# FFN gate jobs: the fourth Winograd weight sum moved from GpSimd to VectorE with its own semaphore, and the "4" split re-placed in the ScalarE and VectorE sequences

A Trainium2 kernel in raw Bass, reviewed for correctness before it was run.

## The reference

~~~python
import math
import jax, jax.numpy as jnp
from jax import lax
import numpy as np
D_MODEL = 1024
BATCH = 1
SEQ = 512
DEPTH = 2
DEC_BATCH = 8
DEC_SEQ = 1
PAST_LEN = 4096
PAGE_SIZE = 128
N_MIXERS = 2
N_RET_LAYERS = (DEPTH + N_MIXERS - 1) // N_MIXERS
N_GDN_LAYERS = DEPTH // N_MIXERS
RET_HEADS = 4
RET_DK = D_MODEL // RET_HEADS
RET_DV = 2 * RET_DK
RET_IN = 2 * RET_HEADS * RET_DK + 2 * RET_HEADS * RET_DV
RET_CHUNK = 64
ROPE_BASE = 10000.0
GDN_HEADS = 8
GDN_DK = 128
GDN_DV = 128
GDN_QKV = GDN_HEADS * (2 * GDN_DK + GDN_DV)
GDN_IN = GDN_QKV + GDN_HEADS * GDN_DV + 2 * GDN_HEADS
CONV_W = 4
GDN_CHUNK = 64
D_FF = 2816
EPS = 1e-6
kernel_name = 'retention_gdn_macaron_decode_step'
def _rmsnorm(x, g):
    xf = x.astype(jnp.float32)
    y = xf * lax.rsqrt(jnp.mean(xf * xf, axis=-1, keepdims=True) + EPS)
    return (y * g.astype(jnp.float32)).astype(x.dtype)
def _swiglu(x, w_gu, w_down):
    a, b = jnp.split(x @ w_gu, 2, axis=-1)
    return (jax.nn.silu(a) * b) @ w_down
def _l2norm(x):
    return x * lax.rsqrt(jnp.sum(x * x, axis=-1, keepdims=True) + EPS)
def _rotate(x, pos):
    theta = 1.0 / (ROPE_BASE ** jnp.linspace(0.0, 1.0, x.shape[-1] // 2, dtype=jnp.float32))
    ang = pos[:, None] * theta[None, :]
    cos = jnp.cos(ang)[None, :, None, :]
    sin = jnp.sin(ang)[None, :, None, :]
    x1 = x[..., 0::2]
    x2 = x[..., 1::2]
    return jnp.stack([x1 * cos - x2 * sin, x2 * cos + x1 * sin], axis=-1).reshape(x.shape)
def _to_chunks(x, c):
    B, T = x.shape[:2]
    n = -(-T // c)
    x = jnp.pad(x, [(0, 0), (0, n * c - T)] + [(0, 0)] * (x.ndim - 2))
    x = x.reshape((B, n, c) + x.shape[2:])
    return jnp.swapaxes(x, 2, 3)
def _from_chunks(o, T):
    B, n, H, c, e = o.shape
    return jnp.swapaxes(o, 2, 3).reshape(B, n * c, H, e)[:, :T]
def _retention(h, pos0, S0, w_in, w_out):
    f32 = jnp.float32
    B, T, _ = h.shape
    qd = RET_HEADS * RET_DK
    vd = RET_HEADS * RET_DV
    q, k, v, gate = jnp.split(h @ w_in, [qd, 2 * qd, 2 * qd + vd], axis=-1)
    pos = jnp.arange(T, dtype=f32) + pos0
    q = _rotate(q.reshape(B, T, RET_HEADS, RET_DK).astype(f32), pos)
    k = _rotate(k.reshape(B, T, RET_HEADS, RET_DK).astype(f32), pos) * (RET_DK ** -0.5)
    v = v.reshape(B, T, RET_HEADS, RET_DV).astype(f32)
    log_gamma = jnp.log(1.0 - 2.0 ** (-5.0 - jnp.arange(RET_HEADS, dtype=f32)))
    a = jnp.broadcast_to(log_gamma, (B, T, RET_HEADS))
    c = min(RET_CHUNK, T)
    qc, kc, vc, ac = _to_chunks(q, c), _to_chunks(k, c), _to_chunks(v, c), _to_chunks(a, c)
    b = jnp.cumsum(ac, axis=-1)
    causal = jnp.tril(jnp.ones((c, c), dtype=bool))
    decay = jnp.exp(jnp.where(causal, b[..., :, None] - b[..., None, :], -jnp.inf))
    P = jnp.einsum('bnhid,bnhjd->bnhij', qc, kc) * decay
    intra = jnp.einsum('bnhij,bnhje->bnhie', P, vc)
    b_last = b[..., -1:]
    q_dec = qc * jnp.exp(b)[..., None]
    k_dec = kc * jnp.exp(b_last - b)[..., None]
    c_dec = jnp.exp(b_last[..., 0])
    def step(S, xs):
        qd_, kd_, v_, cd_ = xs
        inter = jnp.einsum('bhcd,bhde->bhce', qd_, S)
        S = cd_[..., None, None] * S + jnp.einsum('bhcd,bhce->bhde', kd_, v_)
        return S, inter
    xs = (jnp.moveaxis(q_dec, 1, 0), jnp.moveaxis(k_dec, 1, 0), jnp.moveaxis(vc, 1, 0), jnp.moveaxis(c_dec, 1, 0))
    S, inter = lax.scan(step, S0.astype(f32), xs)
    o = _from_chunks(intra + jnp.moveaxis(inter, 0, 1), T)
    o = o * lax.rsqrt(jnp.mean(o * o, axis=-1, keepdims=True) + EPS)
    o = o.reshape(B, T, vd) * jax.nn.silu(gate.astype(f32))
    return o.astype(h.dtype) @ w_out, S
def _gated_delta(h, conv_buf, S0, w_in, conv_w, a_log, dt_bias, norm_w, w_out):
    f32 = jnp.float32
    B, T, _ = h.shape
    H, DK, DV = GDN_HEADS, GDN_DK, GDN_DV
    qkv, z, beta_raw, a_raw = jnp.split(h @ w_in, [GDN_QKV, GDN_QKV + H * DV, GDN_QKV + H * DV + H], axis=-1)
    xp = jnp.concatenate([conv_buf.astype(qkv.dtype), qkv], axis=1)
    new_buf = xp[:, T:]
    conv = xp[:, 0:T].astype(f32) * conv_w[0].astype(f32)
    for j in range(1, CONV_W):
        conv = conv + xp[:, j:j + T].astype(f32) * conv_w[j].astype(f32)
    qkv = jax.nn.silu(conv)
    q, k, v = jnp.split(qkv, [H * DK, 2 * H * DK], axis=-1)
    q = _l2norm(q.reshape(B, T, H, DK)) * (DK ** -0.5)
    k = _l2norm(k.reshape(B, T, H, DK))
    v = v.reshape(B, T, H, DV)
    beta = jax.nn.sigmoid(beta_raw.astype(f32))
    a = -jnp.exp(a_log.astype(f32)) * jax.nn.softplus(a_raw.astype(f32) + dt_bias.astype(f32))
    c = min(GDN_CHUNK, T)
    qc, kc, vc = _to_chunks(q, c), _to_chunks(k, c), _to_chunks(v, c)
    bc, ac = _to_chunks(beta, c), _to_chunks(a, c)
    b = jnp.cumsum(ac, axis=-1)
    diff = b[..., :, None] - b[..., None, :]
    strict = jnp.tril(jnp.ones((c, c), dtype=bool), -1)
    causal = jnp.tril(jnp.ones((c, c), dtype=bool))
    L = jnp.einsum('bnhid,bnhjd->bnhij', kc, kc) * jnp.exp(jnp.where(strict, diff, -jnp.inf)) * bc[..., :, None]
    rhs = jnp.concatenate([vc * bc[..., None], kc * (bc * jnp.exp(b))[..., None]], axis=-1)
    sol = lax.linalg.triangular_solve(L + jnp.eye(c, dtype=f32), rhs, left_side=True, lower=True, unit_diagonal=True)
    U, Wk = sol[..., :DV], sol[..., DV:]
    P = jnp.einsum('bnhid,bnhjd->bnhij', qc, kc) * jnp.exp(jnp.where(causal, diff, -jnp.inf))
    b_last = b[..., -1:]
    q_dec = qc * jnp.exp(b)[..., None]
    k_dec = kc * jnp.exp(b_last - b)[..., None]
    c_dec = jnp.exp(b_last[..., 0])
    def step(S, xs):
        qd_, kd_, u_, wk_, p_, cd_ = xs
        W = u_ - jnp.einsum('bhcd,bhde->bhce', wk_, S)
        o = jnp.einsum('bhcd,bhde->bhce', qd_, S) + jnp.einsum('bhij,bhje->bhie', p_, W)
        S = cd_[..., None, None] * S + jnp.einsum('bhcd,bhce->bhde', kd_, W)
        return S, o
    xs = tuple(jnp.moveaxis(t, 1, 0) for t in (q_dec, k_dec, U, Wk, P, c_dec))
    S, o = lax.scan(step, S0.astype(f32), xs)
    o = _from_chunks(jnp.moveaxis(o, 0, 1), T)
    o = o * lax.rsqrt(jnp.mean(o * o, axis=-1, keepdims=True) + EPS) * norm_w.astype(f32)
    o = o * jax.nn.silu(z.astype(f32).reshape(B, T, H, DV))
    return o.reshape(B, T, H * DV).astype(h.dtype) @ w_out, S, new_buf
def _trunk(x, pos0, s_ret, s_gdn, s_conv, norm_g, ffn_gu, ffn_down, ret_w_in, ret_w_out,
           gdn_w_in, gdn_conv_w, gdn_a_log, gdn_dt_bias, gdn_norm_w, gdn_w_out, final_g):
    new_ret, new_gdn, new_conv = [], [], []
    for i in range(DEPTH):
        x = x + 0.5 * _swiglu(_rmsnorm(x, norm_g[i, 0]), ffn_gu[i, 0], ffn_down[i, 0])
        hn = _rmsnorm(x, norm_g[i, 1])
        j = i // N_MIXERS
        if i % N_MIXERS == 0:
            m, s = _retention(hn, pos0, s_ret[j], ret_w_in[j], ret_w_out[j])
            new_ret.append(s.astype(s_ret.dtype))
        else:
            m, s, buf = _gated_delta(hn, s_conv[j], s_gdn[j], gdn_w_in[j], gdn_conv_w[j], gdn_a_log[j],
                                     gdn_dt_bias[j], gdn_norm_w[j], gdn_w_out[j])
            new_gdn.append(s.astype(s_gdn.dtype))
            new_conv.append(buf.astype(s_conv.dtype))
        x = x + m
        x = x + 0.5 * _swiglu(_rmsnorm(x, norm_g[i, 2]), ffn_gu[i, 1], ffn_down[i, 1])
    return _rmsnorm(x, final_g), jnp.stack(new_ret), jnp.stack(new_gdn), jnp.stack(new_conv)
def setup_inputs(seed: int = 0) -> dict:
    key = jax.random.key(seed)
    ks = jax.random.split(key, 17)
    f32 = jnp.float32
    def nrm(k, shape, scale):
        return jax.random.normal(k, shape, f32) * scale
    x_prompt = nrm(ks[0], (BATCH, SEQ, D_MODEL), 1.0)
    x_sample = nrm(ks[1], (DEC_BATCH, DEC_SEQ, D_MODEL), 1.0)
    state_ret = nrm(ks[2], (N_RET_LAYERS, DEC_BATCH, RET_HEADS, RET_DK, RET_DV), 1.0)
    state_gdn = nrm(ks[3], (N_GDN_LAYERS, DEC_BATCH, GDN_HEADS, GDN_DK, GDN_DV), 0.5)
    state_gdn_conv = nrm(ks[4], (N_GDN_LAYERS, DEC_BATCH, CONV_W - 1, GDN_QKV), 1.0)
    norm_g = 1.0 + nrm(ks[5], (DEPTH, 3, D_MODEL), 0.05)
    ffn_gu = nrm(ks[6], (DEPTH, 2, D_MODEL, 2 * D_FF), D_MODEL ** -0.5)
    ffn_down = nrm(ks[7], (DEPTH, 2, D_FF, D_MODEL), D_FF ** -0.5)
    ret_w_in = nrm(ks[8], (N_RET_LAYERS, D_MODEL, RET_IN), D_MODEL ** -0.5)
    ret_w_out = nrm(ks[9], (N_RET_LAYERS, RET_HEADS * RET_DV, D_MODEL), (RET_HEADS * RET_DV) ** -0.5)
    gdn_w_in = nrm(ks[10], (N_GDN_LAYERS, D_MODEL, GDN_IN), D_MODEL ** -0.5)
    gdn_conv_w = nrm(ks[11], (N_GDN_LAYERS, CONV_W, GDN_QKV), CONV_W ** -0.5)
    gdn_a_log = jnp.log(jax.random.uniform(ks[12], (N_GDN_LAYERS, GDN_HEADS), f32, 1.0, 16.0))
    dt = jnp.exp(jax.random.uniform(ks[13], (N_GDN_LAYERS, GDN_HEADS), f32, math.log(1e-3), math.log(1e-1)))
    gdn_dt_bias = dt + jnp.log(-jnp.expm1(-dt))
    gdn_norm_w = 1.0 + nrm(ks[14], (N_GDN_LAYERS, GDN_DV), 0.05)
    gdn_w_out = nrm(ks[15], (N_GDN_LAYERS, GDN_HEADS * GDN_DV, D_MODEL), (GDN_HEADS * GDN_DV) ** -0.5)
    final_g = 1.0 + nrm(ks[16], (D_MODEL,), 0.05)
    return {'x_prompt': x_prompt, 'x_sample': x_sample, 'state_ret': state_ret, 'state_gdn': state_gdn,
            'state_gdn_conv': state_gdn_conv, 'norm_g': norm_g, 'ffn_gu': ffn_gu, 'ffn_down': ffn_down,
            'ret_w_in': ret_w_in, 'ret_w_out': ret_w_out, 'gdn_w_in': gdn_w_in, 'gdn_conv_w': gdn_conv_w,
            'gdn_a_log': gdn_a_log, 'gdn_dt_bias': gdn_dt_bias, 'gdn_norm_w': gdn_norm_w,
            'gdn_w_out': gdn_w_out, 'final_g': final_g}
def reference(x_prompt, x_sample, state_ret, state_gdn, state_gdn_conv, norm_g, ffn_gu, ffn_down,
              ret_w_in, ret_w_out, gdn_w_in, gdn_conv_w, gdn_a_log, gdn_dt_bias, gdn_norm_w,
              gdn_w_out, final_g):
    bp = x_prompt.shape[0]
    zero_ret = jnp.zeros((N_RET_LAYERS, bp, RET_HEADS, RET_DK, RET_DV), state_ret.dtype)
    zero_gdn = jnp.zeros((N_GDN_LAYERS, bp, GDN_HEADS, GDN_DK, GDN_DV), state_gdn.dtype)
    zero_conv = jnp.zeros((N_GDN_LAYERS, bp, CONV_W - 1, GDN_QKV), state_gdn_conv.dtype)
    y_prompt, ret_p, gdn_p, conv_p = _trunk(
        x_prompt, 0.0, zero_ret, zero_gdn, zero_conv, norm_g, ffn_gu, ffn_down, ret_w_in, ret_w_out,
        gdn_w_in, gdn_conv_w, gdn_a_log, gdn_dt_bias, gdn_norm_w, gdn_w_out, final_g)
    y_sample, ret_s, gdn_s, conv_s = _trunk(
        x_sample, float(PAST_LEN), state_ret, state_gdn, state_gdn_conv, norm_g, ffn_gu, ffn_down,
        ret_w_in, ret_w_out, gdn_w_in, gdn_conv_w, gdn_a_log, gdn_dt_bias, gdn_norm_w, gdn_w_out, final_g)
    return (y_prompt, y_sample, ret_p, gdn_p, conv_p, ret_s, gdn_s, conv_s)
_drawn_inputs = setup_inputs
def setup_inputs(seed=0):
    import zlib
    import numpy as np
    out = dict(_drawn_inputs(seed))
    spreads = {}
    factors = {'gdn_norm_w': 2.707}
    for name, (base, spread) in spreads.items():
        noise = np.random.default_rng([zlib.crc32(name.encode()), seed]).standard_normal(out[name].shape)
        drawn = base * np.exp(spread * noise) if base else spread * noise
        out[name] = __import__('jax').numpy.asarray(drawn.astype(out[name].dtype))
    for name, factor in factors.items():
        out[name] = (out[name] * factor).astype(out[name].dtype)
    return out
~~~

## The kernel before

This version passed the check below.

Parts that the change does not touch are left out, as marked.

~~~python
from contextlib import ExitStack
import concourse.bass as bass
from concourse import mybir
F32 = mybir.dt.float32
F32R = mybir.dt.float32r
ALU = mybir.AluOpType
ACT = mybir.ActivationFunctionType
P = 128
D, SEQ, DEC = 1024, 512, 8
KT = D // P
NTOK = SEQ + DEC
HALF = NTOK // 2
FF = 2816
FT = FF // P
EPS = 1e-6
SLOT = 16 * P
TURNED_BANK = (0, 1, 2, 3, 0, 1, 2, 3)
RH, RK, RV = 4, 256, 512
RET_SCALE = RK ** -0.5
RING = 4
LOW = 32
class Steps:
    def __init__(self, names):
        self.names, self.seen = names.split(), 0
    def __call__(self, name, turn):
        return turn * len(self.names) + self.names.index(name) + 1
    def did(self, name):
        assert self.names[self.seen % len(self.names)] == name, (name, self.names[self.seen % len(self.names)])
        self.seen += 1
        return 1
RET_T = Steps("p0 p1 p23 k01 k23 vs v0 v1 v2 v3 o0 o1 b0 b1 o2 b2 b3 o3 s0 s1 n "
              "b4 b5 q0 q1 q2 q3 b6 b7 q4 q5 q6 q7 ns")
RET_V = Steps("q k pt0 pt1 pt23 k01 k23 vlo u0 w0 u1 w1 c0 c1 d0 d1 u2 w2 u3 w3 c2 c3 d2 d3 ro "
              "on0 on1 on2 on3 u4 w4 u5 w5 c4 c5 d4 d5 u6 w6 u7 w7 y0 c6 c7 d6 d7 lo0 y1 lo1 os ossq y2 lo2 "
              "rs osn ys2 yh2 yl2 y3 ys yh lo3 yl")
RET_A = Steps("g0 g1 g2 g3 vs v0 v1 v2 v3 o0 sq0 o1 sq1 o2 sq2 o3 sq3 s0 s1 root "
              "g4 g5 g6 g7 silu0 hi0 silu1 hi1 rs silu2 hi2 silu3 hi3")
RET_P = Steps("sum0 sum1 sum2 sum3")
RET_UNITS, RET_SLOTS = 20, 8
RET_SLOT_DONE = [0, 2, 4, 6, 8, 10, 12, 16, 20]
KP, BLOCK, RING_H = 4, 4 * P, 10
def ffn_jobs():
    G = lambda q: ("G", q, (0, 1, 2, 3))
# ... lines 44 to 46 left out
            out += [("D", m, (2 * group, 2 * group + 1)), G(5 + 4 * group + m)]
    return out + [G(21)] + [("D", m, (8, 9, 10)) for m in range(4)]
JOBS = ffn_jobs()
NJ, NG = len(JOBS), FT
LATE = NJ - 4
GATE_AT = [j for j, job in enumerate(JOBS) if job[0] == "G"]
PRODUCT_BLOCK = {1: 0, 2: 1, 5: 2, 6: 3, 3: 4, 7: 5}
PRODUCT_COLS = {1: 0, 2: 1, 3: 2, 5: 3, 7: 4, 4: 5, 6: 6}
PRODUCT_GROUP = {1: "A", 2: "A", 5: "1", 6: "2", 3: "4", 7: "L", 4: "L"}
GROUP_BLOCKS = {"A": (0, 1), "1": (2,), "2": (3,), "4": (4,)}
WHOLE = 2
WHOLE_BLOCKS = ({"A": (2, 3), "L": (6, 7)}, {"L": (0, 1), "A": (4, 5)})
SUMS = "1324"
def is_gate(j):
    return 0 <= j < NJ and JOBS[j][0] == "G"
def is_whole(j):
    return 0 <= j < WHOLE
def nth(j):
    return JOBS[j][1] - WHOLE
def groups_of(j):
    if not is_gate(j):
        return "xyz"[0:len(JOBS[j][2])]
    return ("AL", "LA")[j] if is_whole(j) else "A12L4"
SPLITS_BEFORE = [sum(len(groups_of(c)) for c in range(j)) for j in range(NJ + 1)]
def down_blocks(j):
    return (8, 9) if j < LATE else ((0, 1, 2), (8, 9, 3), (0, 1, 4), (8, 9, 5))[j - LATE]
def blocks_of(j, group):
    if not is_gate(j):
        return (down_blocks(j)["xyz".index(group)],)
    if is_whole(j):
        return WHOLE_BLOCKS[j][group]
    return GROUP_BLOCKS.get(group, (5, 6 + nth(j) % 2))
def uses_of(j):
    if not is_gate(j):
        return {down_blocks(j)[i]: f"P{i}.{j}" for i in range(len(JOBS[j][2]))}
    if is_whole(j):
        return {b: f"{name}.{j}" for group, name in (("A", "Y"), ("L", "E")) for b in WHOLE_BLOCKS[j][group]}
    uses = {b: f"{m}.{j}" for m, b in PRODUCT_BLOCK.items()}
    uses[6 + nth(j) % 2] = f"4.{j}"
    return uses
def last_use(f, j, b):
# ... lines 88 to 96 left out
def ffn_t_names():
    out = []
    for j in range(NJ):
        before = [f"4.{j - 1}"] if is_gate(j - 1) and not is_whole(j - 1) else []
        if is_whole(j):
            out += [f"E.{j}", f"Y.{j}"] if j else [f"Y.{j}", f"E.{j}"]
        elif is_gate(j):
            first, *rest = (f"{m}.{j}" for m in gate_order(j))
            out += [first] + before + rest
# ... lines 106 to 109 left out
def ffn_v_names():
    out = []
    for j in range(NJ + 1):
        p, gate_before = j - 1, is_gate(j - 1)
        if is_whole(j):
            out += [f"gr.{p}", f"sr.{p}", f"hA.{p}", f"hl.{p}"] if j else []
            continue
        if is_gate(j):
            if not gate_before:
                out += [f"XA.{p}", f"XB.{p}"]
            elif is_whole(p):
                out += [f"gr.{p}", f"sr.{p}", f"hA.{p}"]
            else:
# ... lines 123 to 132 left out
def ffn_a_names():
    out = []
    for j in range(NJ):
        before, products = is_gate(j - 1), is_gate(j) and not is_whole(j)
        if before and products:
            out += [f"m1.{j}", f"silu.{j - 1}", f"u2.{j}"]
# ... lines 139 to 147 left out
FFN_T = Steps(ffn_t_names())
FFN_V = Steps(ffn_v_names())
FFN_A = Steps(ffn_a_names())
GH, GG, GC, LV = 8, 4, 4, 6
GDN_SLOTS, GDN_UNITS = 10, 24
GDN_SLOT_DONE = [0, 2, 4, 6, 8, 10, 12, 14, 16, 20, 24]
TAPS = 4
U_LEN = TAPS - 1 + SEQ + TAPS * DEC
C_LEN = U_LEN - (TAPS - 1)
TAIL = U_LEN - SEQ
XC_WORDS = 2 * KP * 7 * HALF - 2 * KT * NTOK
# ... lines 159 to 187 left out
PRE_T = Steps("cw ba tb bcol blast smp")
PRE_V = Steps("wg cw pk bf ba y m d di z w p0 p1 p2 p3 p4 p5 p6 l r sp a bcol cdl kd beb sma smb eab")
PRE_A = Steps("e na beta ebc cd kd ea")
TURN_AFTER = {n: n - 1 for n in range(1, 13)}
LENGTH_AFTER = {**{n: [n - 2] for n in range(2, 8)}, 8: [6, 7]}
SPREAD_AFTER = {(10, 1): [0], (11, 0): [1], (11, 1): [2], (12, 0): [3], (12, 1): [4, 5], (13, 0): [6], (13, 1): [7]}
SPREAD_BANK = (4, 4, 4, 4, 4, 6, 4, 6)
SPREAD_BEFORE = {1: 0, 2: 1, 3: 2, 4: 3, 6: 4, 7: 5}
GDN_T = Steps(" ".join([
    "ct", " ".join(" ".join(f"bc{m} " for m in SPREAD_AFTER.get((n, 0), []))
                   + (f"cs{TURN_AFTER[n]} " if n in TURN_AFTER else "") + " ".join(f"ln{m} " for m in LENGTH_AFTER.get(n, []))
                   + " ".join(f"bc{m}" for m in SPREAD_AFTER.get((n, 1), [])) for n in range(16)),
    pairs((["0 br kt vt kk", "0 qk mt", "1 br kt vt kk", "0 t1 a1 b1 t2", "1 mt", "0 a2"],
           ["0 qk mt", "1 br kt vt kk", "0 t1 a1 b1 t2", "1 mt", "0 a2"]), ["b t", "a"], ["u wk", "w o s"], odd="qk",
# ... lines 202 to 204 left out
GDN_V = Steps(" ".join([
# ... lines 206 to 212 left out
GDN_A = Steps(" ".join([
# ... lines 214 to 218 left out
GDN_P = Steps(" ".join([
    pairs((["0 n1 l1 l2", "1 l1"], ["0 n1 l1 l2", "1 l1"]), ["l"], ["s2"], {3: ("", (0, 1), "se"), 5: ("", (2, 3), "se")})]))
class Phase:
    def __init__(self, kind, slots, units, norm, index):
        self.kind, self.slots, self.units, self.norm, self.index = kind, slots, units, norm, index
def plan():
    phases = [Phase("ret", RET_SLOTS * RH, RET_UNITS * RH, 2, 0), Phase("gdn", GDN_SLOTS * 2, GDN_UNITS * 2, 5, 1)]
# ... lines 226 to 230 left out
def build(nc, a, outs):
    with ExitStack() as ctx:
        def sb(name, shape, dt=F32, stack=ctx):
            return stack.enter_context(nc.sbuf_tensor(name, shape, dt))
        def sem(name):
            return ctx.enter_context(nc.semaphore(name))
# ... lines 237 to 256 left out
        ps = ctx.enter_context(nc.psum_tensor("ps", [P, 8, 512], F32))
# ... lines 258 to 268 left out
        x_low = sem("x_low")
        x_ssq = sem("x_ssq")
        ssq_sum = sem("ssq_sum")
        ssq_root = sem("ssq_root")
        ssq_inv = sem("ssq_inv")
        consts = sem("consts")
        ones_set = sem("ones_set")
        xs_landed, xs_turned = sem("xs_landed"), sem("xs_turned")
        x_landed = [sem(f"x_landed{h}") for h in range(2)]
        gains_turned = sem("gains_turned")
        gains_ready = sem("gains_ready")
        f_landed = [sem(f"f_landed{n}") for n in range(3)]
        blk_sum, blk_high, blk_low = sem("blk_sum"), sem("blk_high"), sem("blk_low")
        ffn_t, ffn_v, ffn_a = sem("ffn_t"), sem("ffn_v"), sem("ffn_a")
        xg_ready, xb_high, xb_low = sem("xg_ready"), sem("xb_high"), sem("xb_low")
        xt_ready, xc_high, xc_low = sem("xt_ready"), sem("xc_high"), sem("xc_low")
        pool_held = sem("pool_held")
        ret_consts = sem("ret_consts")
        ret_tables = sem("ret_tables")
        vst_zero = sem("vst_zero")
        ret_t, ret_v, ret_a, ret_p = sem("ret_t"), sem("ret_v"), sem("ret_a"), sem("ret_p")
        head_landed = sem("head_landed")
        s_landed = [sem(f"s_landed{n}") for n in range(RING)]
        s_stored = [sem(f"s_stored{n}") for n in range(RING)]
        s_out_stored = sem("s_out_stored")
# ... lines 294 to 440 left out
        Y = ps[:, 6:8, 0:HALF]
        UP = (ps[:, 4:6, 0:HALF], ps[:, 2:4, 0:HALF])
        y_tile = [y_pair[:, n, :] for n in range(2)]
        WEIGHTS_AT = ((2, 4), (4, 7), None, (4, 7))
        MIXED_AT = ({}, {2: (1, 0), 3: (0, 1)}, {2: (1, 0), 3: (0, 1), 4: (2, 0), 5: (0, 2), 6: (3, 0), 7: (0, 3)}, {})
        MIXED_IN = (((0, 1), (2, 3)), ((1, 2), (3,)), ((), (3,)), ((0, 1), (2, 3)))
        NORM_AT = (1, 0, 0, 0)
        NORM_IN, NORM_OUT = (0, 2, 3, 5), (1, 3, 4, 6)
# ... lines 449 to 454 left out
        def block_of(w_, b):
            if b >= 8:
                return (more_h if w_ is wh else more_l)[:, (b - 8) * BLOCK:(b - 7) * BLOCK]
            return w_[:].rearrange("p s n -> p (s n)")[:, b * BLOCK:(b + 1) * BLOCK]
        def raw_blocks(j):
            return raw_slot(j).rearrange("p (m t two c) -> p m t two c", m=2, two=2, c=P)
        def mixed_block(j):
            return mixed[:, nth(j) % 2, :].rearrange("p (t c) -> p t c", c=P)
        def split_ends(w_, j, group):
            all_ = w_[:].rearrange("p s n -> p (s n)")
            two = lambda b0, step: all_[:, b0 * BLOCK:(b0 + step + 1) * BLOCK].rearrange("p (q t c) -> p t q c", t=KP, c=P)[:, :, 0::step, :]
            one = lambda b: all_[:, b * BLOCK:(b + 1) * BLOCK].rearrange("p (t c) -> p t c", c=P)
            if not is_gate(j):
                return block_of(w_, blocks_of(j, group)[0])
            if is_whole(j):
                return two(blocks_of(j, group)[0], blocks_of(j, group)[1] - blocks_of(j, group)[0])
            return {"A": lambda: two(0, 1), "1": lambda: one(2), "2": lambda: one(3), "4": lambda: one(4), "L": lambda: two(5, 1 + nth(j) % 2)}[group]()
        def split_from(j, group):
            if not is_gate(j):
                i = "xyz".index(group)
                return raw_slot(j)[:, i * BLOCK:(i + 1) * BLOCK]
            r_ = raw_blocks(j)
            return {"A": lambda: r_[:, 0], "1": lambda: mixed_block(j), "2": lambda: r_[:, 0, :, 0, :], "4": lambda: mixed_block(j),
                    "L": lambda: r_[:, 1]}[group]()
        def blocks_split(f, j, group=""):
            return SPLITS_BEFORE[NJ] * f + SPLITS_BEFORE[j] + (groups_of(j).index(group) + 1 if group else len(groups_of(j)))
        def blocks_summed(f, j, n):
            return 4 * ((NG - WHOLE) * f + nth(j)) + SUMS.index(n) + 1
        def job_landed(f, j):
            return 32 * (len(range(j % 3, NJ, 3)) * f + j // 3 + 1)
        def products_before(f, j, back=1):
            if nth(j) >= back:
                return f, GATE_AT[WHOLE + nth(j) - back]
            return (f - 1, GATE_AT[NG + nth(j) - back]) if f == 2 else None
        def after(f, j):
            return (f, j + 1) if j + 1 < NJ else (f + 1, 0) if f == 1 else None
        def mixer_done(f, tail):
            ph = phases[f // 2]
            return ph.part0 + ph.units - (0 if tail else 4)
        def bank_of(j, m):
            return {1: nth(j) % 2, 2: 5, 5: 4}[{6: 1, 7: 1, 4: 1, 3: 5}.get(m, m)]
        def down_banks(f, j, n):
            if j == NJ - 1 and f in (0, 2):
# ... lines 498 to 503 left out
        def _(sp):
# ... lines 505 to 513 left out
            def ret_body(ph, h):
# ... lines 515 to 518 left out
                for j in range(RET_SLOTS):
                    s, k = j % 2, ph.slot0 + RET_SLOTS * h + j
                    if isinstance(h, int) and j < 2:
                        sp.wait_ge(blk_low, blocks_split(0, max(c for c in range(NJ) if c % 3 == j)))
                    else:
                        sp.wait_ge(w_low, k - 1)
# ... lines 525 to 531 left out
            def gdn_body(ph, g):
                wi = a["gdn_w_in"][0].rearrange("(t p) n -> p t n", p=P)
                wo = a["gdn_w_out"][0].rearrange("(g t p) n -> g p t n", p=P, t=GG)
                for j in range(GDN_SLOTS):
                    s, k = j % 2, ph.slot0 + GDN_SLOTS * g + j
                    if g == 0 and j < 2:
                        sp.wait_ge(blk_low, blocks_split(2, max(c for c in range(NJ) if c % 3 == j)))
                    else:
                        sp.wait_ge(w_low, k - 1)
# ... lines 541 to 548 left out
            def ffn(f):
                def tiles(t0, n_, cols=P):
                    return raw_slot(j)[:, t0 * P:t0 * P + n_ * cols].rearrange("p (t c) -> p t c", c=cols)
                for j, (kind, n, pairs_) in enumerate(JOBS):
# ... lines 553 to 557 left out
                    elif j >= 3:
                        sp.wait_ge(blk_low, blocks_split(f, j - 3))
                    elif f == 2:
                        sp.wait_ge(blk_low, blocks_split(1, max(c for c in range(NJ) if c % 3 == j)))
                    if kind == "G":
                        w = a["ffn_gu"][f // 2, f % 2].rearrange("(t p) n -> p t n", p=P)
# ... lines 564 to 588 left out
        def _(pool):
# ... lines 590 to 600 left out
            def block_sum(f, j, n):
                r_, s_ = raw_blocks(j), mixed_block(j)
                a11, a12, a21, a22 = r_[:, 0, :, 0, :], r_[:, 0, :, 1, :], r_[:, 1, :, 0, :], r_[:, 1, :, 1, :]
                tt = nc.gpsimd.tensor_tensor
                if n == "1":
                    pool.wait_ge(f_landed[j % 3], job_landed(f, j))
                    if products_before(f, j, 2):
                        pool.wait_ge(blk_low, blocks_split(*products_before(f, j, 2), "4"))
                    m_ = tt(s_, a21, a22, ALU.add)
                if n == "3":
                    m_ = tt(a21, a11, a21, ALU.subtract)
                if n == "2":
                    pool.wait_ge(blk_low, blocks_split(f, j, "A"))
                    pool.wait_ge(blk_sum, blocks_summed(f, j, "1"))
                    m_ = tt(a11, s_, a11, ALU.subtract)
                if n == "4":
                    pool.wait_ge(blk_low, blocks_split(f, j, "1"))
                    pool.wait_ge(blk_sum, blocks_summed(f, j, "2"))
                    m_ = tt(s_, a12, a11, ALU.subtract)
                m_.then_inc(blk_sum, 1)
            def before_ffn(f):
                for t in range(KT):
                    square_added(NORM_IN[f], t)
            def ffn(f):
                for j in range(NJ + 1):
                    nxt = after(f, j) if j < NJ else None
                    nxt2 = after(*nxt) if nxt else None
                    if nxt and is_gate(nxt[1]) and not is_whole(nxt[1]):
                        block_sum(*nxt, "2")
                        block_sum(*nxt, "4")
                    if j > LATE:
                        square_added(NORM_OUT[f], 2 * (j - LATE - 1))
                    if nxt2 and is_gate(nxt2[1]) and not is_whole(nxt2[1]):
                        block_sum(*nxt2, "1")
                        block_sum(*nxt2, "3")
                    if j > LATE:
                        square_added(NORM_OUT[f], 2 * (j - LATE - 1) + 1)
                    if f == 2 and j == LATE + 1:
                        pool.wait_ge(ffn_t, FFN_T(f"4.{GATE_AT[-1]}", f))
                        gdn_consts()
            ret_in = a["state_ret"][0].rearrange("b h (p t) e -> b h p t e", t=2)
            ret_new = outs[5][0].rearrange("b h (p t) e -> b h p t e", t=2)
# ... lines 643 to 700 left out
            def gdn_body(ph, g):
                T, V, A, Q = GDN_T, GDN_V, GDN_A, GDN_P
# ... lines 703 to 791 left out
        def _(pe):
# ... lines 793 to 798 left out
            for t in range(KT):
# ... lines 800 to 805 left out
                m_.then_inc(parts_done, 1)
            def products(q, s, n_tiles, col0, step, high, low, kt0, first, last_):
                for t in range(n_tiles):
                    c = col0 + t * step
# ... lines 810 to 970 left out
            def first_units(ph, paired):
                pe.wait_ge(w_low, ph.slot0 + 1)
                pe.wait_ge(ffn_v, FFN_V(f"XB.{NJ - 2}", 2 * ph.index))
                for t in range(KT):
                    if t == 3:
                        norm_sum(ph.norm - 1)
                    pe.wait_ge(x_low, KT * ph.index + t + 1)
                    for g in range(2):
                        m_ = in_products(g, 0, paired, g, range(t, t + 1))
# ... lines 980 to 1016 left out
            def gdn_body(ph, g):
                T, V, A, Q = GDN_T, GDN_V, GDN_A, GDN_P
# ... lines 1019 to 1276 left out
            def ffn(f):
# ... lines 1278 to 1296 left out
                def product(c, m, steps=range(KP)):
                    col = PRODUCT_COLS[m]
                    if 0 in steps:
# ... lines 1300 to 1303 left out
                        else:
                            act_({6: "m1", 7: "u2", 3: "m5"}[m] + f".{c}")
                        pe.wait_ge(blk_low, blocks_split(f, c, PRODUCT_GROUP[m]))
                    o = ps[:, bank_of(c, m), 0:HALF]
                    for t in steps:
# ... lines 1309 to 1318 left out
                def down(j):
                    _, m, pairs_ = JOBS[j]
                    last = len(pairs_) - 1
                    for i, pair_ in enumerate(pairs_):
                        pe.wait_ge(blk_low, blocks_split(f, j, "xyz"[i]))
                        v(f"hl.{GATE_AT[2 * pair_ + 1]}")
                        for n in range(2):
# ... lines 1326 to 1354 left out
                def whole(j, part, n):
                    to_, m = {"A": Y, "L": UP[j]}[part], n % 2
                    at_ = WHOLE_BLOCKS[j][part][m] * BLOCK + n // 2 * P
                    hi_w, lo_w = all_h[:, at_:at_ + P], all_l[:, at_:at_ + P]
                    pe.wait_ge(blk_low, blocks_split(f, j, part))
                    if j == 0:
                        pe.wait_ge(xb_low, 3 * (KP * f + n // 2) + (3 if n % 2 else 2))
# ... lines 1362 to 1379 left out
                for part in "LA":
# ... lines 1381 to 1386 left out
                    for n in range(KT):
                        if part == "L" and n == 2 and NORM_AT[f] == 1:
                            norm_sum(NORM_IN[f])
                        whole(1, part, n)
                for j in range(WHOLE, NJ):
                    if not is_gate(j):
                        down(j)
                        continue
                    for m in gate_order(j):
                        product(j, m)
                        if m == 1 and is_gate(j - 1) and not is_whole(j - 1):
                            product(j - 1, 4)
            def turn_y(t):
# ... lines 1400 to 1422 left out
        def _(act):
# ... lines 1424 to 1431 left out
            def squared(m, t):
                if m or t >= 2:
                    act.wait_ge(x_ssq, KT * m + t - 1)
                nc.scalar.activation(sq[:, t % 2, :], x[:, t, :], ACT.Square).then_inc(x_sq, 1)
            def scaled(index, t):
                m = (1, 4)[index]
                nc.scalar.activation(xh[:, t, :], x[:, t, :], ACT.Copy, scale=gains[:, KT * m + t:KT * m + t + 1]).then_inc(x_high, 1)
            def x_gained(f, t):
# ... lines 1440 to 1443 left out
                if t % 2:
                    nc.scalar.activation(xch[:, m, 1:3, :], x_parts(f, m)[:, 2:4, :], ACT.Copy).then_inc(xb_high, 1)
                else:
                    nc.scalar.activation(xch[:, m, 0, :], x_parts(f, m)[:, 0, :], ACT.Copy).then_inc(xb_high, 1)
                    nc.scalar.activation(xbh[:, m, :], x_parts(f, m)[:, 1, :], ACT.Copy).then_inc(xb_high, 1)
            def x_split(f, m):
                act.wait_ge(xt_ready, 16 * f + 4 * m + 4)
                nc.scalar.activation(xch[:, m, 3:7, :], x_parts(f, m), ACT.Copy).then_inc(xc_high, 1)
            def block_split(f, j, group):
                if not is_gate(j) or group in "AL":
                    act.wait_ge(f_landed[j % 3], job_landed(f, j))
                if is_gate(j) and group != "A" and not is_whole(j):
                    act.wait_ge(blk_sum, blocks_summed(f, j, {"L": "3"}.get(group, group)))
                if j == 0 and f in (1, 3):
                    act.wait_ge(parts_done, mixer_done(f, group == "L"))
                for b in blocks_of(j, group):
                    use = last_use(f, j, b)
                    if use:
                        act.wait_ge(ffn_t, FFN_T(*use))
                nc.scalar.activation(split_ends(wh, j, group), split_from(j, group), ACT.Copy).then_inc(blk_high, 1)
            def before_ffn(f, n):
                if n == WEIGHTS_AT[f][0]:
                    block_split(f, 0, "A")
                if n == WEIGHTS_AT[f][1]:
                    block_split(f, 0, "L")
                act.wait_ge(acc_free, (0, phases[0].unit0 + phases[0].units - KT, 0, phases[1].unit0 + phases[1].units - KT)[f] + n + 1)
                x_gained(f, n)
                squared(NORM_IN[f], n)
                if MIXED_AT[f].get(n, (0, 0))[1]:
                    x_split(f, MIXED_AT[f][n][1] - 1)
            def ffn(f):
# ... lines 1475 to 1478 left out
                def copy(j, name, m, slot):
                    read_by = {"m1": "C11", "u2": "C12", "m5": "C22"}[name]
                    if products_before(f, j):
                        turn, c = products_before(f, j)
                        v(f"{read_by}.{c}", turn)
                    if nth(j) == 0:
                        act.wait_ge(xc_low, KP * f + KP)
                    t_(f"{m}.{j}")
# ... lines 1487 to 1490 left out
                def h_high(j):
                    q = JOBS[j][1]
                    if q >= RING_H:
                        users = [c for c in range(NJ) if not is_gate(c) and (q - RING_H) // 2 in JOBS[c][2]]
                        t_(f"P{len(JOBS[users[-1]][2]) - 1}.{users[-1]}")
                    elif f == 2:
# ... lines 1497 to 1499 left out
                for j in range(NJ):
                    p, gate_before = j - 1, is_gate(j - 1)
                    nxt = after(f, j)
                    ending, m = j > LATE, j - LATE - 1
                    def high(groups):
                        for group in groups:
                            if nxt and group in groups_of(nxt[1]):
                                block_split(*nxt, group)
                    if is_whole(j):
                        if j:
                            silu(p)
                            h_high(p)
                        else:
                            high("L")
                        for t in MIXED_IN[f][j]:
                            x_split(f, t)
                        if j:
                            high("A12")
                        else:
                            high("A")
                            root_of(NORM_IN[f])
                            nc.scalar.activation(table[:], eps[:], ACT.Silu)
                        continue
                    if is_gate(j):
                        if is_whole(p):
                            block_split(f, j, "L")
                        copy(j, "m1", 1, 0)
                        if gate_before:
                            silu(p)
                            block_split(f, j, "4")
                        high("A")
                        copy(j, "u2", 6, 1)
                        if gate_before:
                            h_high(p)
                        copy(j, "m5", 5, 3)
                        high("x12Lyz")
                        continue
                    if gate_before:
                        high("A")
                        silu(p)
                        high("1x")
                        h_high(p)
                        high("2L4yz")
                        continue
                    high("Ax")
                    if ending:
                        tile_done(f, 2 * m)
                    high("1Ly")
                    if j == NJ - 1 and f in (0, 2):
                        first_slot(f)
                    if ending and f == 3:
                        y_copied(2 * m)
                    high("2")
                    if ending:
                        tile_done(f, 2 * m + 1)
                    high("z")
                tile_done(f, KT - 2)
                if f == 3:
                    y_copied(KT - 2)
                tile_done(f, KT - 1)
            def tile_done(f, t):
# ... lines 1561 to 1565 left out
                squared(NORM_OUT[f], t)
                if f == 1 and MIXED_AT[2].get(t, (0, 0))[1]:
                    x_split(f + 1, MIXED_AT[2][t][1] - 1)
                if f == 3 and t % 2 == 0 and t:
# ... lines 1570 to 1649 left out
            def gdn_body(ph, g, last):
                T, V, A, Q = GDN_T, GDN_V, GDN_A, GDN_P
# ... lines 1652 to 1822 left out
        def _(dve):
            def split(k, s):
                dve.wait_ge(w_high, k + 1)
                nc.vector.tensor_tensor(wl[:, s, :], raw[:, s, :], wh[:, s, :].bitcast(F32), ALU.subtract).then_inc(w_low, 1)
            def scaled_low(index, t):
                m = (1, 4)[index]
                dve.wait_ge(x_high, KT * index + t + 1)
                nc.vector.scalar_tensor_tensor(xl[:, t, :], x[:, t, :], gains[:, KT * m + t:KT * m + t + 1],
                                               xh[:, t, :].bitcast(F32), ALU.mult, ALU.subtract).then_inc(x_low, 1)
            def x_low_of(f, t):
                m, done = t // 2, 3 * (KP * f + t // 2)
                if t % 2:
                    dve.wait_ge(xb_high, done + 3)
                    nc.vector.tensor_tensor(xcl[:, m, 1:3, :], x_parts(f, m)[:, 2:4, :], xch[:, m, 1:3, :].bitcast(F32), ALU.subtract).then_inc(xb_low, 1)
                    return
                dve.wait_ge(xb_high, done + 1)
                nc.vector.tensor_tensor(xcl[:, m, 0, :], x_parts(f, m)[:, 0, :], xch[:, m, 0, :].bitcast(F32), ALU.subtract).then_inc(xb_low, 1)
                dve.wait_ge(xb_high, done + 2)
                nc.vector.tensor_tensor(xbl[:, m, :], x_parts(f, m)[:, 1, :], xbh[:, m, :].bitcast(F32), ALU.subtract).then_inc(xb_low, 1)
            def x_mixed(f, m):
                p_ = x_parts(f, m)
                dve.wait_ge(xg_ready, KT * f + 2 * m + 2)
                for n, (to_, i0, i1) in enumerate(((0, 1, 0), (1, 3, 1), (3, 3, 0), (2, 2, 3))):
                    if n >= 2:
                        dve.wait_ge(xt_ready, 16 * f + 4 * m + (1 if n == 2 else 3))
                    nc.vector.tensor_tensor(p_[:, to_, :], p_[:, i0, :], p_[:, i1, :], ALU.subtract).then_inc(xt_ready, 1)
            def x_split(f, m):
                dve.wait_ge(xc_high, KP * f + m + 1)
                if f == 3 and m == 3:
                    dve.wait_ge(gs_stored, 32)
                nc.vector.tensor_tensor(xcl[:, m, 3:7, :], x_parts(f, m), xch[:, m, 3:7, :].bitcast(F32), ALU.subtract).then_inc(xc_low, 1)
            def block_split(f, j, group):
                dve.wait_ge(blk_high, blocks_split(f, j, group))
                nc.vector.tensor_tensor(split_ends(wl, j, group), split_from(j, group), split_ends(wh, j, group).bitcast(F32),
                                        ALU.subtract).then_inc(blk_low, 1)
            def before_ffn(f, n):
                if n:
                    x_low_of(f, n - 1)
                if n == WEIGHTS_AT[f][0] + 1:
                    block_split(f, 0, "A")
                if n == WEIGHTS_AT[f][1] + 1:
                    block_split(f, 0, "L")
                mix, low = MIXED_AT[f].get(n, (0, 0))
                if mix:
                    x_mixed(f, mix - 1)
# ... lines 1868 to 1871 left out
                if n == KT - 1 == WEIGHTS_AT[f][1]:
                    block_split(f, 0, "L")
            def ffn(f):
                def t_(name):
# ... lines 1876 to 1919 left out
                def h_low(j):
                    slot = h_slot(f, JOBS[j][1])
                    act_(f"hh.{j}")
                    did(tt(hl[:, slot, :], hx[:], hh[:, slot, :].bitcast(F32), ALU.subtract), f"hl.{j}")
                def down_added(j):
                    for n, name in enumerate(("XA", "XB")):
                        xt = halves(x[:, 2 * JOBS[j][1] + n, :])
                        t_(f"X.{j}" if n == 0 else f"P{len(JOBS[j][2]) - 1}.{j}")
                        did(stt(xt, down_banks(f, j, n), 0.5, xt, ALU.mult, ALU.add), f"{name}.{j}")
                for j in range(NJ + 1):
                    p, gate_before = j - 1, is_gate(j - 1)
                    nxt = after(f, j) if j < NJ else None
                    ending, m = LATE < j < NJ, j - LATE - 1
                    def low(groups):
                        for group in groups:
                            if nxt and group in groups_of(nxt[1]):
                                block_split(*nxt, group)
                    if j and not gate_before:
                        down_added(p)
                    if is_whole(j):
                        if j:
                            whole_scaled(p)
                        else:
                            low("L")
                        todo = MIXED_IN[f][j]
                        for n, t in enumerate(todo):
                            x_mixed(f, t)
                            if n:
                                x_split(f, todo[n - 1])
                            elif j:
                                silu_scaled(p)
                                whole_product(p)
                        if todo:
                            x_split(f, todo[-1])
                        if j:
                            h_low(p)
                            low("A12")
                        else:
                            low("A")
                            dve.wait_ge(ssq_root, NORM_IN[f] + 1)
                            nc.vector.reciprocal(rinv[:], rinv[:]).then_inc(ssq_inv, 1)
                            dve.wait_ge(ssq_inv, NORM_IN[f] + 1)
                            mixer_stored(f)
                        continue
                    if is_gate(j):
                        if not gate_before:
                            block_split(f, j, "2")
                            block_split(f, j, "L")
                            block_split(f, j, "4")
                        if is_whole(p):
                            whole_scaled(p)
                            block_split(f, j, "L")
                            silu_scaled(p)
                            whole_product(p)
                        elif gate_before:
                            silu_scaled(p)
                            second(p)
                            first(p)
                        upper(j)
                        if gate_before:
                            block_split(f, j, "4")
                            h_low(p)
                        low("A1x")
                        lower_sum(j)
                        if is_gate(j + 1):
                            upper_second(j)
                            gate_scaled(j)
                            low("2L")
                            continue
                        low("2y")
                        upper_second(j)
                        gate_scaled(j)
                        low("Lz")
                        continue
                    if gate_before:
                        low("A")
                        silu_scaled(p)
                        second(p)
                        low("1x")
                        first(p)
                        h_low(p)
# ... lines 2001 to 2014 left out
            def tile_done(f, t):
# ... lines 2016 to 2018 left out
                if f == 1:
                    if t:
                        x_low_of(f + 1, t - 1)
                    mix, low = MIXED_AT[2].get(t, (0, 0))
                    if mix:
                        x_mixed(f + 1, mix - 1)
# ... lines 2025 to 2042 left out
            def ret_body(ph, h, last):
# ... lines 2044 to 2050 left out
                V, A, T = RET_V, RET_A, RET_T
# ... lines 2052 to 2133 left out
                nc.vector.reciprocal(rinv_o[:], rinv_o[:]).then_inc(ret_v, V.did("ro"))
                def sample_outputs(e, gated, high):
                    nc.vector.tensor_tensor(o_s[:, e, :], o_s[:, e, :], rg[:, e, SEQ:NTOK], ALU.mult).then_inc(ret_v, V.did(gated))
                    dve.wait_ge(ret_v, V(gated, h))
                    nc.vector.tensor_copy(yh[:, e, SEQ:NTOK], o_s[:, e, :]).then_inc(ret_v, V.did(high))
                def sample_low(e, high, low):
                    dve.wait_ge(ret_v, V(high, h))
                    nc.vector.tensor_tensor(yl[:, e, SEQ:NTOK], o_s[:, e, :], yh[:, e, SEQ:NTOK].bitcast(F32), ALU.subtract)\
                        .then_inc(ret_v, V.did(low))
# ... lines 2143 to 2261 left out
            def gdn_body(ph, g, last):
                T, V, A, Q = GDN_T, GDN_V, GDN_A, GDN_P
# ... lines 2264 to 2501 left out
                for n in range(KT):
# ... lines 2503 to 2507 left out
                    if last:
                        before_ffn(3, n)
            def mixer_stored(index):
                if index == 1:
                    for n in range(RING):
# ... lines 2513 to 2536 left out
_INS = ['x_prompt', 'x_sample', 'state_ret', 'state_gdn', 'state_gdn_conv', 'gdn_w_in', 'gdn_conv_w', 'gdn_a_log',
        'gdn_dt_bias', 'gdn_norm_w', 'gdn_w_out', 'norm_g', 'ffn_gu', 'ffn_down', 'ret_w_in', 'ret_w_out', 'final_g']
_OUTS = [((1, 512, 1024), 'float32'), ((8, 1, 1024), 'float32'), ((1, 1, 4, 256, 512), 'float32'),
# ... lines 2540 to 2576 left out
def kernel(**inputs):
# ... lines 2578 to 2585 left out
    for name, v in given.items():
        arrays[f"in_{name}_dram"] = v
        args[name] = nc.dram_tensor(f"in_{name}_dram", v.shape, _mybir.dt.from_np(v.dtype), kind="ExternalInput").ap()
    outs = []
    for i, (shape, dtype) in enumerate(_OUTS):
        outs.append(nc.dram_tensor(f"out_{i}_dram", shape, _mybir.dt.from_np(_np.dtype(dtype)), kind="ExternalOutput").ap())
# ... lines 2592 to 2595 left out
~~~

## The change

Each non-whole gate job forms four sums of weight blocks before its seven products. The change takes the fourth sum, `a12 - S2` written over the mixed block, off GpSimd and gives it to VectorE as `fourth_sum`, counted on a new semaphore `blk_fourth`. GpSimd then keeps three sums per job, so `SUMS` becomes "132" and `blocks_summed` counts by three. ScalarE takes the high part of group "4" later, after the `u2` copy, so that it does not wait early for the moved sum.

~~~diff
--- before.py
+++ after.py
@@ -55,9 +55,9 @@
 PRODUCT_GROUP = {1: "A", 2: "A", 5: "1", 6: "2", 3: "4", 7: "L", 4: "L"}
 GROUP_BLOCKS = {"A": (0, 1), "1": (2,), "2": (3,), "4": (4,)}
 WHOLE = 2
 WHOLE_BLOCKS = ({"A": (2, 3), "L": (6, 7)}, {"L": (0, 1), "A": (4, 5)})
-SUMS = "1324"
+SUMS = "132"
 def is_gate(j):
     return 0 <= j < NJ and JOBS[j][0] == "G"
 def is_whole(j):
     return 0 <= j < WHOLE
@@ -277,9 +277,9 @@
         x_landed = [sem(f"x_landed{h}") for h in range(2)]
         gains_turned = sem("gains_turned")
         gains_ready = sem("gains_ready")
         f_landed = [sem(f"f_landed{n}") for n in range(3)]
-        blk_sum, blk_high, blk_low = sem("blk_sum"), sem("blk_high"), sem("blk_low")
+        blk_sum, blk_fourth, blk_high, blk_low = sem("blk_sum"), sem("blk_fourth"), sem("blk_high"), sem("blk_low")
         ffn_t, ffn_v, ffn_a = sem("ffn_t"), sem("ffn_v"), sem("ffn_a")
         xg_ready, xb_high, xb_low = sem("xg_ready"), sem("xb_high"), sem("xb_low")
         xt_ready, xc_high, xc_low = sem("xt_ready"), sem("xc_high"), sem("xc_low")
         pool_held = sem("pool_held")
@@ -478,9 +478,9 @@
                     "L": lambda: r_[:, 1]}[group]()
         def blocks_split(f, j, group=""):
             return SPLITS_BEFORE[NJ] * f + SPLITS_BEFORE[j] + (groups_of(j).index(group) + 1 if group else len(groups_of(j)))
         def blocks_summed(f, j, n):
-            return 4 * ((NG - WHOLE) * f + nth(j)) + SUMS.index(n) + 1
+            return (NG - WHOLE) * f + nth(j) + 1 if n == "4" else 3 * ((NG - WHOLE) * f + nth(j)) + SUMS.index(n) + 1
         def job_landed(f, j):
             return 32 * (len(range(j % 3, NJ, 3)) * f + j // 3 + 1)
         def products_before(f, j, back=1):
             if nth(j) >= back:
@@ -612,12 +612,8 @@
                 if n == "2":
                     pool.wait_ge(blk_low, blocks_split(f, j, "A"))
                     pool.wait_ge(blk_sum, blocks_summed(f, j, "1"))
                     m_ = tt(a11, s_, a11, ALU.subtract)
-                if n == "4":
-                    pool.wait_ge(blk_low, blocks_split(f, j, "1"))
-                    pool.wait_ge(blk_sum, blocks_summed(f, j, "2"))
-                    m_ = tt(s_, a12, a11, ALU.subtract)
                 m_.then_inc(blk_sum, 1)
             def before_ffn(f):
                 for t in range(KT):
                     square_added(NORM_IN[f], t)
@@ -626,9 +622,8 @@
                     nxt = after(f, j) if j < NJ else None
                     nxt2 = after(*nxt) if nxt else None
                     if nxt and is_gate(nxt[1]) and not is_whole(nxt[1]):
                         block_sum(*nxt, "2")
-                        block_sum(*nxt, "4")
                     if j > LATE:
                         square_added(NORM_OUT[f], 2 * (j - LATE - 1))
                     if nxt2 and is_gate(nxt2[1]) and not is_whole(nxt2[1]):
                         block_sum(*nxt2, "1")
@@ -1452,9 +1447,9 @@
             def block_split(f, j, group):
                 if not is_gate(j) or group in "AL":
                     act.wait_ge(f_landed[j % 3], job_landed(f, j))
                 if is_gate(j) and group != "A" and not is_whole(j):
-                    act.wait_ge(blk_sum, blocks_summed(f, j, {"L": "3"}.get(group, group)))
+                    act.wait_ge(blk_fourth if group == "4" else blk_sum, blocks_summed(f, j, {"L": "3"}.get(group, group)))
                 if j == 0 and f in (1, 3):
                     act.wait_ge(parts_done, mixer_done(f, group == "L"))
                 for b in blocks_of(j, group):
                     use = last_use(f, j, b)
@@ -1525,11 +1520,11 @@
                             block_split(f, j, "L")
                         copy(j, "m1", 1, 0)
                         if gate_before:
                             silu(p)
-                            block_split(f, j, "4")
                         high("A")
                         copy(j, "u2", 6, 1)
+                        block_split(f, j, "4")
                         if gate_before:
                             h_high(p)
                         copy(j, "m5", 5, 3)
                         high("x12Lyz")
@@ -1538,9 +1533,9 @@
                         high("A")
                         silu(p)
                         high("1x")
                         h_high(p)
-                        high("2L4yz")
+                        high("2Lyz")
                         continue
                     high("Ax")
                     if ending:
                         tile_done(f, 2 * m)
@@ -1933,8 +1928,14 @@
                     def low(groups):
                         for group in groups:
                             if nxt and group in groups_of(nxt[1]):
                                 block_split(*nxt, group)
+                    def fourth_sum(c):
+                        if is_gate(c) and not is_whole(c):
+                            r_ = raw_blocks(c)
+                            dve.wait_ge(blk_low, blocks_split(f, c, "1"))
+                            dve.wait_ge(blk_sum, blocks_summed(f, c, "2"))
+                            tt(mixed_block(c), r_[:, 0, :, 1, :], r_[:, 0, :, 0, :], ALU.subtract).then_inc(blk_fourth, 1)
                     if j and not gate_before:
                         down_added(p)
                     if is_whole(j):
                         if j:
@@ -1952,9 +1953,11 @@
                         if todo:
                             x_split(f, todo[-1])
                         if j:
                             h_low(p)
-                            low("A12")
+                            low("A1")
+                            low("2")
+                            fourth_sum(j + 1)
                         else:
                             low("A")
                             dve.wait_ge(ssq_root, NORM_IN[f] + 1)
                             nc.vector.reciprocal(rinv[:], rinv[:]).then_inc(ssq_inv, 1)
@@ -1963,8 +1966,9 @@
                         continue
                     if is_gate(j):
                         if not gate_before:
                             block_split(f, j, "2")
+                            fourth_sum(j)
                             block_split(f, j, "L")
                             block_split(f, j, "4")
                         if is_whole(p):
                             whole_scaled(p)
@@ -1984,8 +1988,9 @@
                         if is_gate(j + 1):
                             upper_second(j)
                             gate_scaled(j)
                             low("2L")
+                            fourth_sum(j + 1)
                             continue
                         low("2y")
                         upper_second(j)
                         gate_scaled(j)
~~~

## The check

The check is the build for the chip, then a run in the instruction-level simulator with its race detector on. The run must end, and the outputs must be finite and agree with the reference within bounds. The ways it can end:

A. it passes
B. a data race: two accesses to the same memory (SBUF, PSUM or DRAM) that nothing orders, a PSUM bank conflict among them
C. a semaphore race: a wait that different increments can meet, or an increment or clear that is not ordered with a wait and can change what the wait sees
D. deadlock or hang: instructions wait on each other for ever, whether the build finds the cycle, the simulator stops, or the run times out
E. NaN or inf turns up in an output or on the way
F. wrong values: finite, but they differ from the reference by more than the check allows
G. a read of memory that was never written or still holds another tile's data, or an access out of bounds
H. the build refuses the kernel: no space, an operand or instruction that the hardware rules do not allow, or a check of the builder such as low-precision accumulation
I. the chip stops the program with an error

## The review, before the run

**Counts on `blk_sum` and `blk_fourth`.** GpSimd still issues 1, 3 of a job as `nxt2` and 2 of it as `nxt`. The order per job is therefore 1, 3, 2, which matches `SUMS = "132"` and the factor 3. `fourth_sum` runs once per non-whole gate, in one of three places:
- at the end of trip 1, for job 2;
- after `low("2L")`, when a gate follows a gate;
- in the `not gate_before` branch, after a D job.

That is 20 increments per FFN, matching `(NG - WHOLE) * f + nth(j) + 1`. Safe.

**Inputs of `fourth_sum`.** It waits for `blk_low` of "1", so both splits that read the mixed block are finished. It also waits for `blk_sum` of "2", so S2 is written. The raw slot is reloaded only after all five splits of the job, "4" included. Safe where the split counts are honest.

**Deadlock after a D job.** VectorE sits at split "4" until ScalarE has copied `u2`. That copy needs product 6, which needs groups "A", "1" and "2", the `m1` copy and the VectorE work of the jobs before. None of these is behind split "4". `fourth_sum(j)` precedes it. Safe.

**Order of `blk_high`.** This is the place that deserves the least trust. `blocks_split` numbers splits by job, and within a gate by "A12L4", so "4" of job j must come before "A" of job j+1. ScalarE's gate branch now reads `high("A")`, then `copy(j, "u2", 6, 1)`, then `block_split(f, j, "4")`. When the next job is also a gate, `high("A")` splits "A" of j+1 first.

The job list suggests this happens at j = 2, j = 3 and the gate just before `G(21)`. When the next job is D, `high("A")` does nothing and the order holds.

Numbers for f = 0, j = 2 (`SPLITS_BEFORE[2]` is 4):
- ScalarE: A(2) makes 5, 1(2) makes 6, 2(2) makes 7, L(2) makes 8, **A(3) makes 9, 4(2) makes 10**.
- VectorE keeps the old order: after `upper(j)` it runs `block_split(f, j, "4")`, which waits for `blk_high >= 9`.

A(3) meets that wait. VectorE then reads `split_ends(wh, 2, "4")`, block 4 of `wh`. ScalarE still has to wait for product 6, copy `u2`, wait for `blk_fourth` and write that same block. Nothing orders the VectorE read with the ScalarE write: the ScalarE split waits on `ffn_t` and on `blk_fourth`, and neither follows the VectorE split.

More unordered pairs follow from the same count:
- `blk_low` reaches 9 too early. Product 3 on TensorE then reads block 4 of `wh` while ScalarE may be writing it.
- GpSimd's sum "1" of job 4 waits only for `blocks_split(*products_before(f, j, 2), "4")`, which is 9. It may overwrite the mixed block that ScalarE still has to read.
- VectorE reads the mixed block written by its own `fourth_sum`. The only link back was through ScalarE's split. The Trainium skill, "VectorE: DVE Perf Modes", says the DRAIN does not make a same-engine read-after-write safe; it measured stale reads between two consecutive ops.

The count realigns afterwards: A(3) on VectorE waits for 10, which 4(2) supplies. The run does not stall on this.

**Kind of failure.** All `blk_high` increments come from ScalarE in program order, so this is not a semaphore race. Block 4 was already filled by the "A" split of whole job 1, so there is no unwritten read or NaN at this point. Without a detector the result would be wrong finite low parts. With it, the conflicting accesses are reported first.

**Build.** The splits and sums are not in the `Steps` lists, so the name assertions are untouched. `tt` is already used by `h_low` in VectorE's `ffn`. The operand shapes are those GpSimd used. One more semaphore is no likely problem.

Chances: A 4%, B 86%, C 2%, D 3%, E 0.5%, F 3%, G 0.5%, H 0.5%, I 0.5%.

Forecast: B.

## The result

The version failed with a data race.

~~~text
RaceCondition: Single-core race (core 0)
WRITE(wh) without proper synchronization with prior op READ(wh) which is DVE instruction #61, but this WRITE is only synchronized with DVE instructions through #56.
Prior Instruction I-28167 : DVE TensorTensor wait:S[blk_high]>=9 out=[dt.float32r@wl_set+2048:[[4096, 128], [1, 512]]] in=[dt.float32@mixed_set:[[1024, 128], [1, 512]], dt.float32@wh_set+2048:[[4096, 128], [1, 512]]] op=AluOpType.subtract  update:S[blk_low]++1
Current Instruction I-23573 : ACT Activation wait:S[ffn_t]>=4 out=[dt.float32r@wh_set+2048:[[4096, 128], [1, 512]]] in=[dt.float32@mixed_set:[[1024, 128], [1, 512]], 0, 1, 0] func=ActivationFunctionType.Copy  update:S[blk_high]++1
~~~

## The repair

A later version passed the same check. Against the failing version:

~~~diff
--- before.py
+++ after.py
@@ -1515,21 +1515,21 @@
                             root_of(NORM_IN[f])
                             nc.scalar.activation(table[:], eps[:], ACT.Silu)
                         continue
                     if is_gate(j):
                         if is_whole(p):
                             block_split(f, j, "L")
                         copy(j, "m1", 1, 0)
                         if gate_before:
                             silu(p)
+                        block_split(f, j, "4")
                         high("A")
                         copy(j, "u2", 6, 1)
-                        block_split(f, j, "4")
                         if gate_before:
                             h_high(p)
                         copy(j, "m5", 5, 3)
                         high("x12Lyz")
                         continue
                     if gate_before:
                         high("A")
                         silu(p)
                         high("1x")
~~~

## Why

**The fault.** `blocks_split` numbers the splits of a non-whole gate in the order "A12L4". Split "4" of job j must therefore be counted before any split of job j+1. VectorE keeps that numbering and waits with `dve.wait_ge(blk_high, blocks_split(f, j, group))`. The changed ScalarE code breaks it:

`high("A")`
`copy(j, "u2", 6, 1)`
`block_split(f, j, "4")`

When job j+1 is also a gate, `high("A")` splits "A" of j+1 first and takes the number that belongs to "4" of j.

**The arithmetic.** The two whole jobs have two splits each, so `SPLITS_BEFORE[2]` is 4. For f = 0, j = 2, group "4" stands at index 4, and the wait is 4 + 4 + 1 = 9. That is the `S[blk_high]>=9` of the message.

ScalarE counts as follows:
- In trip 1, `high("A12")` makes 5, 6 and 7.
- In trip 2, split "L" makes 8.
- `high("A")` makes 9 with job 3.
- "4" of job 2 makes 10.

**The operands agree.** Block 4 starts at 4 × 512 = 2048, the offset in `wh_set+2048` and `wl_set+2048`. `mixed_set` at offset 0 is the half with `nth(j) % 2` equal to 0. The ScalarE write waits for `ffn_t>=4`. The first four `FFN_T` names are Y.0, E.0, E.1, Y.1, so 4 is Y.1, the last use of block 4 by whole job 1.

So the two instructions are the low and the high part of split "4" of job 2. The low part is recorded first, although it subtracts the high part. The detector reports this as a write not ordered behind an earlier read. The intended order is the reverse, the write and then the read. In this run VectorE took whatever block 4 held before ScalarE's write.

**The repair.** It moves `block_split(f, j, "4")` in front of `high("A")` and changes nothing else. ScalarE then counts 4(2) as 9 and A(3) as 10, and VectorE's wait for 9 passes only after the write has completed.

The line stays outside `if gate_before:`. That also covers a gate that follows a D job and precedes another gate; by the printed end of `ffn_jobs`, this appears to be the gate before `G(21)`. Where the next job is a D, `high("A")` does nothing and the move does not alter the count. This is a cure: the wait now means what its number says.

**Not part of the fault.** `SUMS = "132"`, the factor 3, `blk_fourth`, `fourth_sum` and its three places all stand unchanged in the version that passed. So does the removal of "4" from `high("2Lyz")`.

**Not settled.** The run stopped at the first report. The error in the outputs without the detector was not measured. Which instruction #56 is in VectorE's own order cannot be counted, because `whole_scaled`, `silu_scaled`, `whole_product` and `upper` are left out.

## On a chip

By the code it would do harm: the wait for 9 can be met by the "A" split of job 3, so VectorE can subtract a stale block 4 and leave a wrong low part, finite and without an error. The Trainium skill, "Trainium Architecture — The Big Picture", says engines synchronize only through semaphores and that unsynchronized access to the same memory is a real hazard; no chip run is shown.

## The review in hindsight

The review was right in letter and cause. The deciding step was writing out `blk_high` split by split for j = 2, "**A(3) makes 9, 4(2) makes 10**", against VectorE's wait for 9. It named the same two accesses to block 4 of `wh` that the tool printed, and the repair restores the order it said was needed.

Its list of further unordered pairs has three flaws. Product 3 also waits for the `m5` copy (`3: "m5"` in `product`), which ScalarE issues after split "4", so by the printed code its read of block 4 follows the write.

GpSimd issues sum "1" of job 4 after sum "2" of job 3, which waits for `blk_low` to reach 10. VectorE supplies 10 with A(3), after `blk_high` has reached 10, and that count is 4(2). So by the printed code that overwrite follows ScalarE's read of the mixed block.

Third, of the mixed block written by `fourth_sum` it says "The only link back was through ScalarE's split". That was stated as fact while the bodies of `silu`, `whole_scaled` and `upper` are left out. ScalarE runs `silu(p)` before the "A" split that met the wait, and a wait in it on VectorE's `gr` step, which VectorE issues after `fourth_sum(2)`, would supply such a link. The tool did not report that pair. It should have been marked as open.

## What to carry to other kernels

When one semaphore counts many kinds of work and waiters compute their number from a fixed order, moving a producer's line can change which event each number stands for. After such a move, write the producer's increments in issue order beside the waiter's formula, for each kind of neighbouring step. Totals that agree at the end of a trip prove nothing here: the count realigned one split later and the race was still there.
